# A change to a kernel

A Trainium2 kernel in Tile for eight cores. Each change is traced through the code before it is run; then its result is given, and at the end why.

## The inputs

From the reference program:

~~~python
D_MODEL = 1024
BATCH = 1
SEQ = 256
DEPTH = 2
N_HEADS = 16
HEAD_DIM = D_MODEL // N_HEADS
ROPE_THETA = 10000.0
NORM_EPS = 1e-6
PLE_DIM = 256
N_MIXERS = 2
N_MOBA_LAYERS = (DEPTH + 1) // 2
N_NSA_LAYERS = DEPTH // 2
NEG_INF = -1e30
FORCE_SCORE = 1e30
MOBA_BLOCK = 256
MOBA_TOPK = 3
MOBA_Q_CHUNK = 16
MOBA_IN = 4 * D_MODEL
NSA_KV_GROUPS = 4
NSA_HEADS_PER_GROUP = N_HEADS // NSA_KV_GROUPS
NSA_KV_DIM = NSA_KV_GROUPS * HEAD_DIM
NSA_N_BRANCH = 3
CMP_LEN = 32
CMP_STRIDE = 16
CMP_HIDDEN = 4 * HEAD_DIM
SEL_BLOCK = 64
SEL_TOPN = 16
WINDOW = 512
NSA_Q_CHUNK = 64
NSA_IN = D_MODEL + 2 * NSA_N_BRANCH * NSA_KV_DIM + NSA_N_BRANCH * N_HEADS + D_MODEL
kernel_name = "hybrid_moba_nsa_gated_ple_trunk"
_drawn_inputs = setup_float32
def setup_float32(seed: int = 0) -> dict:
    key = jax.random.key(0)
    ks = jax.random.split(key, 17)
    f32 = jnp.float32
    def nrm(k, shape, scale):
        return jax.random.normal(k, shape, f32) * scale
    def gain(k, shape):
        return 1.0 + 0.01 * jax.random.normal(k, shape, f32)
    return {
        "x": nrm(ks[0], (BATCH, SEQ, D_MODEL), 1.0),
        "p": nrm(ks[1], (DEPTH, BATCH, SEQ, PLE_DIM), 1.0),
        "norm_gain": gain(ks[2], (DEPTH, D_MODEL)),
        "moba_w_in": nrm(ks[3], (N_MOBA_LAYERS, D_MODEL, MOBA_IN), D_MODEL ** -0.5),
        "moba_q_gain": gain(ks[4], (N_MOBA_LAYERS, HEAD_DIM)),
        "moba_k_gain": gain(ks[5], (N_MOBA_LAYERS, HEAD_DIM)),
        "moba_w_out": nrm(ks[6], (N_MOBA_LAYERS, D_MODEL, D_MODEL), D_MODEL ** -0.5),
        "nsa_w_in": nrm(ks[7], (N_NSA_LAYERS, D_MODEL, NSA_IN), D_MODEL ** -0.5),
        "nsa_q_gain": gain(ks[8], (N_NSA_LAYERS, HEAD_DIM)),
        "nsa_k_gain": gain(ks[9], (N_NSA_LAYERS, NSA_N_BRANCH, HEAD_DIM)),
        "nsa_cmp_pe": nrm(ks[10], (N_NSA_LAYERS, 2, CMP_LEN, HEAD_DIM), 0.1),
        "nsa_cmp_w1": nrm(ks[11], (N_NSA_LAYERS, 2, CMP_LEN * HEAD_DIM, CMP_HIDDEN), (CMP_LEN * HEAD_DIM) ** -0.5),
        "nsa_cmp_w2": nrm(ks[12], (N_NSA_LAYERS, 2, CMP_HIDDEN, HEAD_DIM), CMP_HIDDEN ** -0.5),
        "nsa_w_out": nrm(ks[13], (N_NSA_LAYERS, D_MODEL, D_MODEL), D_MODEL ** -0.5),
        "ple_w_proj": nrm(ks[14], (DEPTH, PLE_DIM, D_MODEL), PLE_DIM ** -0.5),
        "ple_gate_gain": gain(ks[15], (DEPTH, D_MODEL)),
        "ple_w_gate": nrm(ks[16], (DEPTH, D_MODEL, D_MODEL), D_MODEL ** -0.5),
    }
def setup_float32(seed=0):
    import zlib
    import numpy as np
    out = dict(_drawn_inputs(seed))
    spreads = {}
    factors = {'norm_gain': 8.0,
     'moba_q_gain': 8.0,
     'moba_k_gain': 8.0,
     'nsa_q_gain': 8.0,
     'nsa_k_gain': 8.0,
     'nsa_cmp_pe': 3.937,
     'ple_gate_gain': 8.0}
    for name, (base, spread) in spreads.items():
        noise = np.random.default_rng([zlib.crc32(name.encode()), seed]).standard_normal(out[name].shape)
        drawn = base * np.exp(spread * noise) if base else spread * noise
        out[name] = __import__('jax').numpy.asarray(drawn.astype(out[name].dtype))
    for name, factor in factors.items():
        out[name] = (out[name] * factor).astype(out[name].dtype)
    return out
def setup_inputs():
    return {k: jnp.asarray(v).astype(jnp.bfloat16) for k, v in setup_float32(0).items()}
~~~

## The kernel

This version passes the check below. Parts that the changes do not touch are left out, as marked.

~~~python
import einops
import numpy as np
import ml_dtypes
import concourse.bass as bass
from concourse import mybir
BF = mybir.dt.bfloat16
F16 = mybir.dt.float16
F32 = mybir.dt.float32
ALU = mybir.AluOpType
ACTF = mybir.ActivationFunctionType
AX = mybir.AxisListType
ENG = mybir.EngineType
GROUP = [list(range(8))]
EPS = 1e-6
NEG = -1e30
SIG_MIN = -40.0
def input_shard_spec():
    return {}
def _constants():
# ... lines 20 to 33 left out
    ident = np.eye(128, dtype=np.float32)
# ... lines 35 to 40 left out
    cbf = np.concatenate([ident, caus, cneg.reshape(128, 32), np.ones((128, 128)), (np.arange(128)[:, None] >= 31)], 1)
    return (rope.reshape(128, 256), np.ascontiguousarray(ropec.reshape(128, 30), np.float32), cbf.astype(ml_dtypes.bfloat16))
class View:
    def __init__(self, buf, idx, chain):
        self.buf, self.idx, self.chain = buf, idx, chain
    def _next(self, idx, step):
        return View(self.buf, idx, self.chain + (step,))
    def __getitem__(self, key):
        k = key if isinstance(key, tuple) else (key,)
        first = k[0]
        rows = self.idx.shape[0]
        a = 0 if first.start is None else first.start // 32
        b = rows if first.stop is None else -(-first.stop // 32)
        return self._next(self.idx[(slice(a, b),) + k[1:]], ("get", key))
    def rearrange(self, pattern, **sizes):
        return self._next(einops.rearrange(self.idx, pattern, **sizes), ("rearrange", pattern, sizes))
    def unsqueeze(self, axis):
        return self._next(np.expand_dims(self.idx, axis), ("unsqueeze", axis))
# ... lines 59 to 64 stand in the diff
            if step[0] == "get":
# ... lines 66 to 71 stand in the diff
                ap = ap.to_broadcast(step[1])
        return ap
    @property
    def width(self):
        return int(np.prod(self.idx.shape[1:]))
class Buf:
    def __init__(self, plan, shape, dtype, name, psum):
        self.plan, self.shape, self.dtype, self.name, self.psum = plan, shape, dtype, name, psum
        rows = -(-shape[0] // 32)
        self.idx = np.arange(rows * int(np.prod(shape[1:]))).reshape([rows] + list(shape[1:]))
        self.size = self.idx.size
        self.tile, self.bank, self.left = None, None, 0
        self.hist = []
    def __getitem__(self, key):
        return View(self, self.idx, ())[key]
    def real(self):
        if self.tile is None:
            pool = self.plan.psum_pool if self.psum else self.plan.sbuf_pool
            self.plan.n_tiles += 1
            kw = {"tag": f"bank{self.bank}"} if self.psum else {}
# ... lines 92 to 98 stand in the diff
    def __init__(self, nc, sbuf_pool, psum_pool, banks):
        self.nc, self.sbuf_pool, self.psum_pool, self.banks = nc, sbuf_pool, psum_pool, banks
        self.ops, self.bufs, self.n_tiles = [], [], 0
        self.fence = {}
    def buf(self, shape, dtype, name, psum=False):
        b = Buf(self, list(shape), dtype, name, psum)
        self.bufs.append(b)
        return b
    def add(self, eng, emit, dur, writes, reads, dma=0.0, gated=True, name="", after=()):
        op = Op()
# ... lines 109 to 114 stand in the diff
            for v in vs:
                b = v.buf
                op.views.append((b, w))
                if b.psum:
                    mask = np.unique(v.idx // (b.size // b.idx.shape[0]))
                    key = np.zeros(4, bool)
                    key[mask] = True
                else:
                    key = np.zeros(b.size, bool)
                    key[v.idx.ravel()] = True
                keep = []
                for o, ow, ok in b.hist:
                    if o is op:
                        keep.append((o, ow, ok))
                        continue
                    if (w or ow) and (ok & key).any():
                        raw = ow and not w
                        op.deps[o.idx] = op.deps.get(o.idx, False) or raw
                        if w and not (ok & ~key).any():
                            continue
                    keep.append((o, ow, ok))
                keep.append((op, w, key))
                b.hist = keep
        self.ops.append(op)
        return op
# ... lines 140 to 155 left out
    def schedule(self):
        ops = self.ops
        for op in ops:
            for d in op.deps:
                ops[d].succ.append(op)
            op.ndep = len(op.deps)
            for b in {id(b): b for b, _ in op.views if b.psum}.values():
                b.left += 1
        for op in reversed(ops):
            op.prio = op.dur + op.dma + max((self.lag(op, s) + s.prio for s in op.succ), default=0.0) + op.extra
        ready = [op for op in ops if op.ndep == 0]
        free = {}
# ... lines 168 to 171 left out
        rt = {}
        def ready_at(op):
            t = 0.0
            for d in op.deps:
                a = ops[d]
                t = max(t, a.end + self.lag(a, op))
            return t
        for op in ready:
            rt[op.idx] = ready_at(op)
        while ready:
# ... lines 182 to 187 stand in the diff
                    if not banks:
                        continue
                    t = max(t, min(bank_free[k] for k in banks) + 0.2)
                if op.dma and op.eng == "SP" and op.gated:
                    t = max(t, dma_free - (1.3 if t < 17.0 else 0.8))
                hold.setdefault(op.eng, []).append((t, -op.prio, op))
            pick = None
            for eng, lst in hold.items():
                t0 = min(x[0] for x in lst)
                cand = min((x for x in lst if x[0] <= t0 + 0.03), key=lambda x: x[1])
                better = [x for x in lst if x[0] < cand[0] + cand[2].dur * 0.7 and -x[1] > cand[2].prio + 1.0]
                if better:
                    cand = min(better, key=lambda x: x[1])
# ... lines 201 to 203 left out
            t, _, op = pick
            for b, _ in op.views:
                if b.psum and b.bank is None:
                    k = min(banks, key=lambda k: bank_free[k])
# ... lines 208 to 212 left out
            if op.dma:
                d0 = max(t + op.dur + (0.35 if op.eng == "POOL" else 0.9), dma_free)
                dma_free = d0 + op.dma
                op.end = dma_free
            for b in {id(b): b for b, _ in op.views if b.psum}.values():
                b.left -= 1
                if b.left == 0:
                    banks.append(b.bank)
                    bank_free[b.bank] = op.end
            order.append(op)
            ready.remove(op)
            for s in op.succ:
                s.ndep -= 1
                if s.ndep == 0:
                    rt[s.idx] = ready_at(s)
                    ready.append(s)
        order.sort(key=lambda o: (o.start, o.idx))
        return order
def width(args, kw):
    for k in ("in_", "in0"):
        v = kw.get(k)
        if isinstance(v, View):
            return v.width
    return kw["out"].width if "out" in kw else args[0].width
# ... lines 237 to 262 stand in the diff
    return (0.1 if method == "activation" else 0.05) + width(args, kw) / 1150.0 + (0.09 if "accum_out" in kw else 0.0)
def fast16(args, kw):
    return all(v.buf.dtype != F32 and not v.buf.psum for v in list(args) + list(kw.values()) if isinstance(v, View) and v.width > 4)
def cost_dve(method, args, kw):
    n = width(args, kw)
    if fast16(args, kw):
        return 0.07 + n * (0.0003 if method in ("tensor_scalar", "tensor_copy", "memset") else 0.00052)
    return 0.07 + n * 0.00104
def cost_pool(method, args, kw):
    n = width(args, kw)
    return 0.1 + n * (0.001 if method in ("tensor_copy", "memset") else 0.0021 if n < 600 else 0.0018)
# ... lines 274 to 278 left out
def _kernel(tc, ins, outs, es):
# ... lines 280 to 286 left out
    plan = Plan(nc, es.enter_context(tc.sbuf_pool(name="wp", bufs=1)), es.enter_context(tc.psum_pool(name="pb", bufs=1)), 7)
    V, S = Engine(plan, "DVE", nc.vector, cost_dve), Engine(plan, "ACT", nc.scalar, cost_act)
    G, T = Engine(plan, "POOL", nc.gpsimd, cost_pool), Engine(plan, "PE", nc.tensor, cost_pe)
    def sb(shape, dtype, name):
        return plan.buf(shape, dtype, name)
    def ps(shape, dtype, name):
        return plan.buf(shape, dtype, name, psum=True)
    fill = plan.psum_pool.tile([128, 256], F32, name="fill", tag="bank7")
    def load(dst, in_, run=512, eng="SP", gated=True, after=()):
        q = {"SP": nc.sync, "ACT": nc.scalar, "POOL": nc.gpsimd}[eng]
        size = dst.width * dst.buf.shape[0] * (4 if dst.buf.dtype == F32 else 2)
        dur = {"SP": 0.06, "ACT": 0.7, "POOL": 0.53}[eng]
        def emit():
            q.dma_start(out=dst.resolve(), in_=in_() if callable(in_) else in_)
# ... lines 301 to 304 left out
    TS = [slice(0, 128), slice(128, 256)]
# ... lines 306 to 315 left out
        o_.extra = 1000.0 - k_
    ident = cbf[:, 0:128]
    caus = cbf[:, 128:256]
    cneg = cbf[:, 256:288].rearrange("p (t n) -> p t n", t=2)
    ones = cbf[:, 288:416]
# ... lines 321 to 330 left out
    core_op.extra = 600.0
    def own_cols(src, base=0, n=128):
# ... lines 333 to 345 left out
    xc = sb([128, 2, 128], BF, name="xc")
    wo, wpj, wg = [], [], []
    for l in range(2):
        wo.append(sb([128, 8, 128], BF, name=f"wo{l}"))
        wpj.append(sb([128, 2, 128], BF, name=f"wpj{l}"))
        wg.append(sb([128, 8, 128], BF, name=f"wg{l}"))
    def cols(dst, src, half=False):
# ... lines 353 to 376 left out
    for dst, src in ((384, 0), (448, 1)):
# ... lines 378 to 380 left out
    for dst, src in ((128, 2), (192, 4), (256, 3), (320, 5)):
        load(w1[:, :, dst:dst + 64], group_cols(wn, 1024 + 256 * src), run=128, after=[core_op])
    load(wzg[:, :, 128:134], own_cols(wn, 2560, 6), run=12, after=[core_op])
    for c in (0, 4):
        load(wzg[:, c:c + 4, 0:128], own_cols(wn[:, c:c + 4], 2608), run=256, after=[core_op])
# ... lines 386 to 398 left out
    cols(wpj[1], ins["ple_w_proj"][1])
    cols(wo[1], ins["nsa_w_out"][0], True)
    cols(wg[1], ins["ple_w_gate"][1], True)
    pw = sb([128, 512], BF, name="pw")
    V.memset(pw[:], 0.0).extra = 900.0
    epsc = sb([128, 2], F32, name="epsc")
    V.memset(epsc[:], EPS)
    onesf = sb([128, 128], F32, name="onesf")
# ... lines 407 to 412 stand in the diff
    def sigm(o, a):
        S.activation(out=o, in_=a, func=ACTF.Exp, scale=-1.0)
        S.activation(out=o, in_=o, func=ACTF.Ln, bias=1.0)
        S.activation(out=o, in_=o, func=ACTF.Exp, scale=-1.0)
    gps = ps([128, 16], BF, name="gps")
    T.transpose(gps[:], gr[:, 0], ident[0:16, 0:16])
    gT = sb([128, 32], F32, name="gT")
    V.tensor_copy(out=gT[:, 0:16], in_=gps[:])
    id16 = sb([128, 128], F16, name="id16")
    V.tensor_copy(out=id16[:], in_=ident)
    ex = sb([128, 2], F32, name="ex")
    def xstat(t):
        junk = sb([128, 1024], BF, name=f"junk{t}")
        S.activation(out=junk[:], in_=xr[:, t], func=ACTF.Square, accum_out=ex[:, t:t + 1])
    xstat(0)
    hi = sb([128, 8, 256], F16, name="hi")
    lo = sb([128, 8, 256], F16, name="lo")
    groups = [(0,), (1, 2), (3, 4), (5, 6), (7,)]
    xts = []
    for cs_ in groups:
        xt = ps([128, 2, 256], BF, name="xt")
        for i, c in enumerate(cs_):
# ... lines 435 to 445 left out
    V.tensor_copy(out=gT[:, 16:32], in_=gps2[:])
    def tables(name, gl):
        tb = sb([128, 2, 2, len(gl), 64], F32, name=name)
        for h, gi in enumerate(gl):
# ... lines 450 to 454 left out
            G.tensor_tensor(out=tb[:, 0, :, h], in0=rope[:, :, 0], in1=g_(slice(0, 64)), op=ALU.mult)
            G.tensor_tensor(out=tb[:, 1, :, h, 0:32], in0=rope[:, :, 1, 0:32], in1=g_(slice(32, 64)), op=ALU.mult)
            G.tensor_tensor(out=tb[:, 1, :, h, 32:64], in0=rope[:, :, 1, 32:64], in1=g_(slice(0, 32)), op=ALU.mult)
        return tb
    G.tensor_scalar(out=hg[:, 0], in0=hg[:, 0], scalar1=0.125, scalar2=None, op0=ALU.mult)
    tab0 = tables("tab0", [0, 0, 1, 1])
    qkv = [ps([128, 256], F32, name=f"qk{t}") for t in range(2)]
    for c in range(8):
        for t in range(2):
            wqk = w0[:, c, 0:2].rearrange("p j n -> p (j n)")
            T.matmul(qkv[t][:], lhsT=hi[:, c, TS[t]], rhs=wqk, start=(c == 0), stop=False)
            T.matmul(qkv[t][:], lhsT=lo[:, c, TS[t]], rhs=wqk, start=False, stop=(c == 7))
    rx = sb([128, 2], F32, name="rx")
    epsx = sb([128, 2], F32, name="epsx")
    V.tensor_scalar(out=epsx[:], in0=ex[:], scalar1=EPS / 1024, scalar2=EPS * EPS, op0=ALU.mult, op1=ALU.add)
    rv = sb([128, 2], F32, name="rv")
    rxo = sb([128, 2], F32, name="rxo")
    class NR:
        def __init__(self, src, eps_ap, A, B, nh, np_):
            self.eps, self.A, self.B, self.nh, self.np = eps_ap, A, B, nh, np_
            self.x = sb([128, 4, 64], F32, name="nrx")[0:np_, 0:nh]
            self.sq = sb([128, 4, 64], F32, name="nrs")[0:np_, 0:nh]
# ... lines 477 to 490 stand in the diff
            rsq(self.ss, self.ss, 1.0 / 64, self.eps)
        def add(self):
            V.tensor_tensor(out=self.u1, in0=self.u1, in1=self.u2, op=ALU.add)
        def scaled(self, out):
            V.tensor_tensor(out=out, in0=self.u1, in1=self.ss.unsqueeze(2).to_broadcast([self.np, self.nh, 64]), op=ALU.mult)
    v0 = sb([128, 2, 128], F16, name="v0")
    qT = sb([128, 2, 256], F16, name="qT")
    kT = sb([128, 2, 2, 256], F16, name="kT")
    nr0, cat0 = [None] * 2, [None] * 2
    def nr0_make(t):
        nr0[t] = NR(qkv[t][:, 0:256].rearrange("p (h d) -> p h d", d=64), epsx[:, t:t + 1], tab0[:, 0, t], tab0[:, 1, t], 4, 128)
        cat0[t] = sb([128, 4, 3, 64], F16, name="cat")
    us0 = [None] * 2
# ... lines 504 to 510 stand in the diff
        V.tensor_copy(out=cat[:, 2:4, 2], in_=cat[:, 2:4, 0])
    def qk_T(t):
        cat = cat0[t]
        ptq = ps([128, 2, 128], F16, name="ptq")
        ptk = ps([128, 4, 128], F16, name="ptk")
        for h in range(2):
            T.transpose(ptq[:, h], cat[:, h, 0:2].rearrange("p a d -> p (a d)"), id16[:])
# ... lines 518 to 525 stand in the diff
        n = (t + 1) * 128
        s_ = ps([128, 2, 256], F32, name="s0")
        for h in range(2):
            T.matmul(s_[:, h, 0:n], lhsT=qT[:, h, TS[t]], rhs=kT[:, h, 0, 0:n], start=True, stop=False)
            T.matmul(s_[:, h, 0:n], lhsT=qT[:, h, TS[t]], rhs=kT[:, h, 1, 0:n], start=False, stop=False)
            T.matmul(s_[:, h, TS[t]], lhsT=ident, rhs=caus, start=False, stop=True)
        V.tensor_reduce(out=nmx[:, 2 * t:2 * t + 2], in_=s_[:, :, 0:n], axis=AX.X, op=ALU.max, negate=True)
        return s_
    def exps0(t, s_):
        n = (t + 1) * 128
        P = sb([128, 2, 256], F16, name="P")
        for h in range(2):
            i = 2 * t + h
            S.activation(out=P[:, h, 0:n], in_=s_[:, h, 0:n], func=ACTF.Exp, bias=nmx[:, i:i + 1], accum_out=den[:, i:i + 1])
        return P
    def probs_T(t, P, name):
        pt = ps([128, 2, 2, 128], F16, name="ptP")
        for h in range(2):
            for kb in range(t + 1):
                T.transpose(pt[:, h, kb], P[:, h, kb * 128:(kb + 1) * 128], id16[:])
# ... lines 546 to 552 stand in the diff
        for h in range(2):
            for kb in range(t + 1):
# ... lines 555 to 562 stand in the diff
    def open_cx():
        state["cc"] = cx.enter_context(tc.collective(replica_groups=GROUP, shared_outs=[b.real()[:] for b in oall + xall + [hall, fin]], sems=12))
    cx_op = plan.add("POOL", open_cx, 0.2, [], [], name="open")
    cx_op.extra = 500.0
    nsem = [0]
    def gather(dst, src, first=0.0):
        k = nsem[0]
        nsem[0] += 1
        def emit():
            cc = state["cc"]
# ... lines 573 to 644 stand in the diff
            return hg[:, gi, s_].unsqueeze(1).to_broadcast([128, 2, s_.stop - s_.start])
        V.tensor_tensor(out=tab1[:, 0, :, h], in0=rope[:, :, 0], in1=g_(slice(0, 64)), op=ALU.mult)
        V.tensor_tensor(out=tab1[:, 1, :, h, 0:32], in0=rope[:, :, 1, 0:32], in1=g_(slice(32, 64)), op=ALU.mult)
        V.tensor_tensor(out=tab1[:, 1, :, h, 32:64], in0=rope[:, :, 1, 32:64], in1=g_(slice(0, 32)), op=ALU.mult)
    peT = sb([128, 2, 16], BF, name="peT")
    wk2 = sb([128, 2, 2, 2, 64], BF, name="wk2")
    AT = sb([128, 2, 15], F32, name="AT")
    def prep_cmp():
        pep = ps([128, 32], BF, name="pep")
        T.transpose(pep[:], per[:], ident[0:32, 0:32])
        V.tensor_copy(out=peT[:].rearrange("p k i -> p (k i)"), in_=pep[:])
        for o_ in range(2):
            G.tensor_copy(out=wk2[:, :, 0, o_], in_=cw2[:, 0])
            G.tensor_copy(out=wk2[:, :, 1, o_, 0:32], in_=cw2[:, 0, :, 32:64])
            G.tensor_copy(out=wk2[:, :, 1, o_, 32:64], in_=cw2[:, 0, :, 0:32])
        G.tensor_tensor(out=AT[:], in0=ropec[:], in1=gk[:].unsqueeze(2).to_broadcast([128, 2, 15]), op=ALU.mult)
    vz = [None] * 2
    zs = sb([128, 2, 2, 128], F32, name="zs")
    ogt = [sb([128, 2, 128], F16, name=f"ogt{l}") for l in range(2)]
    ogT = [sb([128, 2, 128], F16, name=f"ogT{l}") for l in range(2)]
    def vzproj(t):
        vz[t] = ps([128, 256], F32, name="vz")
# ... lines 667 to 677 stand in the diff
            V.scalar_tensor_tensor(out=ogt[0][:, t, hs], in0=o[:, h], scalar=den[:, 2 * t + h:2 * t + h + 1], in1=zs[:, t, 0, hs], op0=ALU.mult, op1=ALU.mult)
# ... lines 679 to 685 stand in the diff
    nr0_make(0)
    a0 = nr0[0]
    a0.square()
    a0.cosm()
    nr0_make(1)
    a1 = nr0[1]
    a1.rot(G)
    a1.cosm(G)
    a0.red()
    a1.square()
    a0.rot(V)
    a0.rstd()
    a0.add()
# ... lines 699 to 703 left out
    a1.add()
    qk_T(0)
    rsq(rx[:], ex[:], 1.0 / 1024, epsc[:, 0:1])
    V.tensor_scalar(out=rv[:], in0=rx[:], scalar1=1.0 / 8, scalar2=None, op0=ALU.mult)
    nr0_scale(1)
    scale_w(G, wgs[0][:], wg[0][:], 16, 128)
# ... lines 710 to 715 left out
    pt0 = probs_T(0, P0, "PT")
    PT0 = probs_out(0, pt0, "PT")
    rden(0)
    s1 = scores0(1)
    z_gate(0)
    vz_out(1)
    o0 = pv0(0, PT0)
    z_gate(1)
# ... lines 724 to 746 stand in the diff
    scale_w1(6, 8)
    ga1 = gate_act(0, 1, gs1)
    table1(2, 4)
    x2_out(1, ga1)
    G.tensor_copy(out=tab1[:, :, :, 1], in_=tab1[:, :, :, 0])
    table1(3, 5)
    scale_w(G, wzgs[:], wzg[:], 8, 134)
    rc = sb([128, 2], F32, name="rc")
    rcv = sb([128, 2], F32, name="rcv")
    eps1 = sb([128, 2], F32, name="eps1")
    k1T = sb([128, 2, 256], F16, name="k1T")
    v1 = sb([128, 2, 2, 64], F16, name="v1")
# ... lines 759 to 790 stand in the diff
        cat = sb([128, 5, 64], F16, name="cat1")
        nr.scaled(cat[:, 0:4])
        V.tensor_copy(out=cat[:, 4], in_=cat[:, 2])
        pt = ps([128, 3, 128], F16, name="pt1")
# ... lines 795 to 816 stand in the diff
        for h in range(2):
            T.matmul(s_[:, h, 0:n], lhsT=q1z[:, h, TS[t]], rhs=k1T[:, (br + h) % 2, 0:n], start=True, stop=False)
            T.matmul(s_[:, h, TS[t]], lhsT=ident, rhs=caus, start=False, stop=True)
        V.tensor_reduce(out=nmx[:, 2 * br:2 * br + 2], in_=s_[:, :, 0:n], axis=AX.X, op=ALU.max, negate=True)
        return s_
    def exps1(t, br, s_, nmx, den, P):
        n = (t + 1) * 128
        for h in range(2):
            i = 2 * br + h
            S.activation(out=P[:, h, 0:n], in_=s_[:, h, 0:n], func=ACTF.Exp, bias=nmx[:, i:i + 1], accum_out=den[:, i:i + 1])
    hps = [None, None]
    def hidden_pe(kv):
        hps[kv] = ps([128, 2, 15], F32, name="hp")
# ... lines 830 to 832 left out
    def hidden(kv):
        for a in range(2):
            for i in range(16):
                n0 = i // 8
                T.matmul(hps[kv][:, a], lhsT=cw1[:, kv, i, a * 128:(a + 1) * 128], rhs=E[:, kv, n0:n0 + 15, i % 8], start=False, stop=(a == 1 and i == 15))
# ... lines 838 to 840 left out
        S.activation(out=ht[:], in_=hp[:], func=ACTF.Square, scale=0.044715 ** 0.5)
        V.scalar_tensor_tensor(out=ht[:], in0=ht[:], scalar=1.0, in1=hp[:], op0=ALU.add, op1=ALU.mult)
        V.tensor_scalar(out=ht[:], in0=ht[:], scalar1=2 * 0.7978845608028654, scalar2=SIG_MIN, op0=ALU.mult, op1=ALU.max)
        S.activation(out=ht[:], in_=ht[:], func=ACTF.Exp, scale=-1.0)
        V.tensor_scalar(out=ht[:], in0=ht[:], scalar1=1.0, scalar2=None, op0=ALU.add)
        V.reciprocal(out=ht[:], in_=ht[:])
        hd = sb([128, 2, 15], F16, name="hd")
        V.tensor_tensor(out=hd[:], in0=hp[:], in1=ht[:], op=ALU.mult)
# ... lines 849 to 857 left out
        S.activation(out=sqk[:], in_=ck[0:64, 0], func=ACTF.Square)
        u = sb([128, 2, 15], F32, name="uc")
        V.tensor_tensor(out=u[:], in0=ck[:], in1=AT[:], op=ALU.mult)
        V.tensor_tensor(out=kcT[:], in0=u[:, 0], in1=u[:, 1], op=ALU.add)
# ... lines 862 to 869 left out
        S.activation(out=vcc[0:15], in_=ckv[0:15], func=ACTF.Copy, scale=1.0 / 8)
# ... lines 871 to 877 left out
    PcT = sb([16, 2, 2, 128], F16, name="PcT")
# ... lines 879 to 881 left out
    def coef(t):
        V.tensor_copy(out=den1[t][:, :, 0], in_=dc[:, 2 * t:2 * t + 2])
        V.tensor_copy(out=den1[t][:, :, 1:3], in_=denw[t][:].rearrange("p (b h) -> p h b", b=2))
        V.reciprocal(out=den1[t][:], in_=den1[t][:])
        V.tensor_tensor(out=cf[t][:], in0=den1[t][:], in1=sg[:, t, 128:134].rearrange("p (h b) -> p h b", b=3), op=ALU.mult)
        if t == 0:
            V.tensor_scalar(out=cf[t][:, :, 0], in0=cf[t][:, :, 0], scalar1=valid0, scalar2=None, op0=ALU.mult)
    Pcs = sb([128, 2, 2, 15], F32, name="Pcs")
    mc = sb([128, 4], F32, name="mc")
    def cmp_scores():
        scp = ps([128, 4, 15], F32, name="scp")
        for t in range(2):
            for h in range(2):
                T.matmul(scp[:, 2 * t + h], lhsT=q1z[:, h, TS[t]], rhs=kcT[:], start=True, stop=False)
                T.matmul(scp[:, 2 * t + h], lhsT=ident, rhs=cneg[:, t, 0:15], start=False, stop=True)
        return scp
    def cmp_soft(scp):
        sc = Pcs[:].rearrange("p t h n -> p (t h) n")
        V.tensor_tensor(out=sc, in0=scp[:], in1=rsc[:].unsqueeze(1).to_broadcast([128, 4, 15]), op=ALU.mult)
        V.tensor_reduce(out=mc[:], in_=sc, axis=AX.X, op=ALU.max)
        V.tensor_tensor(out=sc, in0=sc, in1=mc[:].unsqueeze(2).to_broadcast([128, 4, 15]), op=ALU.subtract)
        S.activation(out=Pc[:, :, :, 0:15], in_=Pcs[:], func=ACTF.Exp)
        V.tensor_reduce(out=dc[:], in_=Pc[:, :, :, 0:15].rearrange("p t h n -> p (t h) n"), axis=AX.X, op=ALU.add)
    ptcs = [None, None]
    def cmp_T(t):
# ... lines 907 to 913 stand in the diff
            for h in range(2):
                for kb in range(t + 1):
                    T.matmul(o[:, 1 + br, h], lhsT=PTt[t][br][:, h, kb], rhs=v1[:, kb, br], start=(kb == 0), stop=(kb == t))
        return o
    def pv1_cmp(t, o):
        for h in range(2):
            T.matmul(o[:, 0, h], lhsT=PcT[0:15, t, h], rhs=vcc[0:15], start=True, stop=True)
    def og1(t, o):
        for br in range(3):
            for h in range(2):
                if br == 0:
                    V.tensor_scalar(out=oacc[t][:, h], in0=o[:, br, h], scalar1=cf[t][:, h, br:br + 1], scalar2=None, op0=ALU.mult)
# ... lines 926 to 937 stand in the diff
    b0.square()
    b0.cosm()
    b0.red()
    b0.rstd()
    kvcmp(0, st_0)
    b0.add()
    vals1(0, q1_0)
    zg1(0, zp_0)
    qk1(0, b0)
# ... lines 947 to 953 stand in the diff
    b1 = nr1_make(1, q1_1)
    b1.rot(G)
    b1.square()
    hidden(0)
    zp_1 = proj1_c(1)
    b1.cosm()
# ... lines 960 to 963 left out
    b1.add()
# ... lines 965 to 994 left out
    send_o(1, 0)
    pte = probs_T(1, P1t[1][1], "PT1b")
    PTt[1][1] = probs_out(1, pte, "PT1b")
    coef(1)
    o_1 = pv1_main(1)
    pv1_cmp(1, o_1)
# ... lines 1001 to 1022 stand in the diff
    x4_out(1, ga1)
    plan.issue(nc, fill, pw)
    cx.close()
    for t in range(2):
        nc.sync.dma_start(out=outv[:, t], in_=fin[:, t].rearrange("p r n -> p (r n)").resolve())
~~~

## The check

Each version is built for the chip and then run in the instruction-level simulator with its race detector on. The run must end, and the outputs must be finite and agree with the reference within bounds. A version can fail by a data race, a semaphore race, a deadlock, NaN or inf, wrong values, a read of memory that it has not written, or a refusal by the build. The simulator fills memory that was never written with NaN and refuses most reads of bytes that still belong to an earlier tile. Tile gives a tile its slot at its first write; tiles of one tag take their slots in the order in which the code first writes them, while other ready work may be reordered; a deadlock over slots is found when the kernel is built. The race detector takes semaphore waits and drains, with what follows from them, as order. Queue order serves between TensorE's matmuls and transposes, except in the row-tile case below; on another engine it does not order a compute instruction's write after an earlier compute instruction's read, whatever the distance. It also counts as data races, when nothing orders them, two engines on one PSUM bank and 32-partition quadrant, reads included; two matmuls from different row tiles of one tiling mode into one bank and quadrant; and two Pool instructions in which different Q7 cores both read or both write the same 16 partitions, the cores being counted from each operand's start partition. A wait on an engine's compute instruction covers its earlier compute instructions. Most reads of SBUF or PSUM bytes last written under another tensor's name are refused, padding included.

## Change 1, to the kernel above

~~~diff
--- before.py
+++ after.py
@@ -59,6 +59,8 @@
     def to_broadcast(self, shape):
         full = (self.idx.shape[0],) + tuple(shape[1:])
         return self._next(np.broadcast_to(self.idx, full), ("to_broadcast", shape))
+    def bitcast(self, dtype):
+        return self._next(self.idx, ("bitcast", dtype))
     def resolve(self):
         ap = self.buf.real()
         for step in self.chain:
@@ -66,6 +68,8 @@
                 ap = ap[step[1]]
             elif step[0] == "rearrange":
                 ap = ap.rearrange(step[1], **step[2])
+            elif step[0] == "bitcast":
+                ap = ap.bitcast(step[1])
             elif step[0] == "unsqueeze":
                 ap = ap.unsqueeze(step[1])
             else:
@@ -92,7 +96,7 @@
             self.tile = pool.tile(self.shape, self.dtype, name=f"{self.name}_{self.plan.n_tiles}", **kw)
         return self.tile
 class Op:
-    __slots__ = ("eng", "emit", "dur", "deps", "succ", "prio", "start", "end", "views", "dma", "idx", "gated", "name", "gate", "ndep", "extra")
+    __slots__ = ("eng", "emit", "dur", "deps", "succ", "prio", "start", "end", "views", "dma", "idx", "gated", "name", "gate", "ndep", "extra", "alts")
 FILL = 0.8
 HOP = {"PE": 0.2, "ACT": 0.15, "DVE": 0.15, "POOL": 0.15, "SP": 0.0}
 class Plan:
@@ -109,6 +113,7 @@
         op.eng, op.emit, op.dur, op.dma, op.gated, op.name = eng, emit, dur, dma, gated, name
         op.idx, op.succ, op.deps, op.gate, op.extra = len(self.ops), [], {}, None, 0.0
         op.views = []
+        op.alts = [(eng, emit, dur)]
         for a in after:
             op.deps[a.idx] = True
         for vs, w in ((writes, True), (reads, False)):
@@ -182,6 +187,8 @@
             best = None
             hold = {}
             for op in ready:
+                if len(op.alts) > 1:
+                    op.eng, op.emit, op.dur = min(op.alts, key=lambda a: max(rt[op.idx], free.get(a[0], 0.0)) + a[2])
                 t = max(rt[op.idx], free.get(op.eng, 0.0))
                 need = [b for b, _ in op.views if b.psum and b.bank is None]
                 if need:
@@ -237,26 +244,35 @@
 class Engine:
     def __init__(self, plan, name, real, cost):
         self.plan, self.name, self.real, self.cost = plan, name, real, cost
+    def prepare(self, method, args, kw):
+        writes, reads = [], []
+        for i, a in enumerate(args):
+            if isinstance(a, View):
+                (writes if i == 0 else reads).append(a)
+        for k, a in kw.items():
+            if isinstance(a, View):
+                (writes if k in ("out", "accum_out") else reads).append(a)
+        fn = getattr(self.real, method)
+        def res(a):
+            return a.resolve() if isinstance(a, View) else a
+        def emit():
+            return fn(*[res(a) for a in args], **{k: res(a) for k, a in kw.items()})
+        return emit, self.cost(method, args, kw), writes, reads
     def __getattr__(self, method):
         def call(*args, **kw):
-            after = kw.pop("after", ())
-            writes, reads = [], []
-            for i, a in enumerate(args):
-                if isinstance(a, View):
-                    (writes if i == 0 else reads).append(a)
-            for k, a in kw.items():
-                if isinstance(a, View):
-                    (writes if k in ("out", "accum_out") else reads).append(a)
-            fn = getattr(self.real, method)
-            def res(a):
-                return a.resolve() if isinstance(a, View) else a
-            def emit():
-                return fn(*[res(a) for a in args], **{k: res(a) for k, a in kw.items()})
-            return self.plan.add(self.name, emit, self.cost(method, args, kw), writes, reads, name=f"{method}:{writes[0].buf.name if writes else ''}", after=after)
+            emit, cost, writes, reads = self.prepare(method, args, kw)
+            return self.plan.add(self.name, emit, cost, writes, reads, name=f"{method}:{writes[0].buf.name if writes else ''}")
         return call
+def either(*calls):
+    eng, method, kw = calls[0]
+    op = getattr(eng, method)(**kw)
+    for eng, method, kw in calls[1:]:
+        emit, cost, _, _ = eng.prepare(method, (), kw)
+        op.alts.append((eng.name, emit, cost))
+    return op
 def cost_pe(method, args, kw):
     n = kw["rhs"].width if "rhs" in kw else 128
-    return max(0.03, n * 0.00062)
+    return max(0.018, n * 0.00062)
 def cost_act(method, args, kw):
     if method == "preload_act_table_set":
         return 1.28
@@ -407,6 +423,15 @@
     V.memset(onesf[:], 1.0)
     q1z = sb([128, 2, 256], F16, name="q1z")
     V.memset(q1z[:], 0.0)
+    def copy(out, in_):
+        return either((S, "copy", dict(out=out, in_=in_)), (V, "tensor_copy", dict(out=out, in_=in_)))
+    def scaled_copy(out, in_, scale):
+        return either((S, "activation", dict(out=out, in_=in_, func=ACTF.Copy, scale=scale)), (V, "tensor_scalar", dict(out=out, in0=in_, scalar1=scale, scalar2=None, op0=ALU.mult)))
+    def mul(out, in0, in1):
+        kw = dict(out=out, in0=in0, in1=in1, op=ALU.mult)
+        return either((V, "tensor_tensor", kw), (G, "tensor_tensor", kw))
+    def square(out, in_):
+        return either((S, "activation", dict(out=out, in_=in_, func=ACTF.Square)), (V, "tensor_tensor", dict(out=out, in0=in_, in1=in_, op=ALU.mult)))
     def rsq(o, i, scale, bias):
         S.activation(out=o, in_=i, func=ACTF.Ln, scale=scale, bias=bias)
         S.activation(out=o, in_=o, func=ACTF.Exp, scale=-0.5)
@@ -477,14 +502,14 @@
             self.ss = sb([128, 4], F32, name="nrss")[0:np_, 0:nh]
             self.u1 = sb([128, 4, 64], F32, name="nru1")[0:np_, 0:nh]
             self.u2 = sb([128, 4, 64], F32, name="nru2")[0:np_, 0:nh]
-            S.copy(out=self.x, in_=src)
+            copy(self.x, src)
         def square(self):
-            S.activation(out=self.sq, in_=self.x, func=ACTF.Square)
+            square(self.sq, self.x)
         def rot(self, eng):
-            eng.tensor_tensor(out=self.u2[:, :, 0:32], in0=self.x[:, :, 32:64], in1=self.B[:, :, 0:32], op=ALU.mult)
-            eng.tensor_tensor(out=self.u2[:, :, 32:64], in0=self.x[:, :, 0:32], in1=self.B[:, :, 32:64], op=ALU.mult)
-        def cosm(self, eng=V):
-            eng.tensor_tensor(out=self.u1, in0=self.x, in1=self.A, op=ALU.mult)
+            mul(self.u2[:, :, 0:32], self.x[:, :, 32:64], self.B[:, :, 0:32])
+            mul(self.u2[:, :, 32:64], self.x[:, :, 0:32], self.B[:, :, 32:64])
+        def cosm(self, eng=None):
+            mul(self.u1, self.x, self.A)
         def red(self):
             V.tensor_reduce(out=self.ss, in_=self.sq, axis=AX.X, op=ALU.add)
         def rstd(self):
@@ -504,7 +529,7 @@
     def nr0_scale(t):
         us0[t] = sb([128, 4, 64], F32, name="us0")
         nr0[t].scaled(us0[t][:])
-        S.copy(out=cat0[t][:, :, 0], in_=us0[t][:])
+        copy(cat0[t][:, :, 0], us0[t][:])
     def nr0_low(t):
         cat = cat0[t]
         V.tensor_tensor(out=cat[:, :, 1], in0=us0[t][:], in1=cat[:, :, 0], op=ALU.subtract)
@@ -518,8 +543,8 @@
         for h in range(2):
             T.transpose(ptk[:, 2 * h], cat[:, 2 + h, 0:2].rearrange("p a d -> p (a d)"), id16[:])
             T.transpose(ptk[:, 2 * h + 1], cat[:, 2 + h, 1:3].rearrange("p a d -> p (a d)"), id16[:])
-        S.copy(out=qT[:, :, TS[t]], in_=ptq[:])
-        V.tensor_copy(out=kT[:, :, :, TS[t]], in_=ptk[:].rearrange("p (h a) n -> p h a n", a=2))
+        copy(qT[:, :, TS[t]], ptq[:])
+        copy(kT[:, :, :, TS[t]], ptk[:].rearrange("p (h a) n -> p h a n", a=2))
     nmx = sb([128, 4], F32, name="nmx0")
     den = sb([128, 4], F32, name="den0")
     def scores0(t):
@@ -546,7 +571,8 @@
         return pt
     def probs_out(t, pt, name):
         PT = sb([128, 2, 2, 128], F16, name=name)
-        S.copy(out=PT[:, :, 0:t + 1], in_=pt[:, :, 0:t + 1])
+        for h in range(2):
+            copy(PT[:, h, 0:t + 1], pt[:, h, 0:t + 1])
         return PT
     def pv0(t, PT):
         o = ps([128, 2, 64], F32, name="o0")
@@ -555,8 +581,8 @@
                 T.matmul(o[:, h], lhsT=PT[:, h, kb], rhs=v0[:, kb, h * 64:(h + 1) * 64], start=(kb == 0), stop=(kb == t))
         return o
     oall = [sb([128, 8, 256], F16, name=f"oall{l}") for l in range(2)]
-    xall = [sb([128, 8, 256], F16, name=f"xall{l}") for l in range(2)]
-    hall = sb([128, 8, 256], F16, name="hall")
+    xall = [sb([128, 2, 8, 130], F16, name=f"xall{l}") for l in range(2)]
+    hall = sb([128, 2, 8, 130], F16, name="hall")
     fin = sb([128, 2, 8, 128], BF, name="fin")
     cx = ExitStack()
     state = {}
@@ -573,72 +599,71 @@
             inc = cc.remote_dma_broadcast_einops(dst.resolve(), src.resolve(), remote_sem=cc.sems[k], repeat="R p f -> S p R f")
             cc.wait_inc(cc.sems[k], inc, acquire=[dst.resolve()])
         plan.add("POOL", emit, 0.1, [dst], [src], dma=0.73, name="gather:" + dst.buf.name, after=[cx_op]).extra = first
-    xcp = ps([128, 256], BF, name="xcp")
-    for t in range(2):
-        T.transpose(xcp[:, TS[t]], xc[:, t], ident)
-    xT = sb([128, 256], F32, name="xT")
     pT = sb([128, 2, 2, 256], BF, name="pT")
-    pp = sb([128, 2, 256], F32, name="pp")
+    pp = sb([128, 2, 2, 128], F32, name="pp")
     def proj(l):
         pTp = ps([128, 2, 256], BF, name="pTp")
         for a in range(2):
             for t in range(2):
                 T.transpose(pTp[:, a, TS[t]], pr[:, 2 * l + t, a * 128:(a + 1) * 128], ident)
-        S.copy(out=pT[:, l], in_=pTp[:])
-        pj = ps([128, 256], F32, name="pj")
-        for a in range(2):
-            T.matmul(pj[:], lhsT=wpj[l][:, a], rhs=pT[:, l, a], start=(a == 0), stop=(a == 1))
-        S.copy(out=pp[:, l], in_=pj[:])
+        copy(pT[:, l], pTp[:])
+        pj = ps([128, 2, 128], F32, name="pj")
+        for t in range(2):
+            for a in range(2):
+                T.matmul(pj[:, t], lhsT=pT[:, l, a, TS[t]], rhs=wpj[l][:, a], start=(a == 0), stop=(a == 1))
+        copy(pp[:, l], pj[:])
     wgs = [sb([128, 8, 128], F16, name=f"wgs{l}") for l in range(2)]
     def scale_w(eng, dst, src, gcol, n):
         for c in range(0, 8, 2):
             eng.tensor_tensor(out=dst[:, c:c + 2], in0=src[:, c:c + 2], in1=gT[:, gcol + c:gcol + c + 2].unsqueeze(2).to_broadcast([128, 2, n]), op=ALU.mult)
-    def out_proj(l, t, xT, x1, x1h):
+    def send_cols(dst, rows):
+        pay = sb([128, 130], F16, name="pay")
+        stat = sb([128, 1], F32, name="stat")
+        junk = sb([128, 128], F16, name="sqj")
+        S.activation(out=junk[:], in_=rows, func=ACTF.Square, accum_out=stat[:])
+        V.tensor_copy(out=pay[:, 128:129].bitcast(BF), in_=stat[:])
+        V.tensor_tensor(out=pay[:, 129:130].bitcast(BF), in0=stat[:], in1=pay[:, 128:129].bitcast(BF), op=ALU.subtract)
+        p_ = ps([128, 128], F16, name="colp")
+        T.transpose(p_[:], rows, id16[:])
+        copy(pay[:, 0:128], p_[:])
+        gather(dst, pay[:])
+    def out_proj(l, t, xin, x1, x1h):
         yps = ps([128, 128], F32, name="yps")
         for r in range(8):
-            T.matmul(yps[:], lhsT=wo[l][:, r], rhs=oall[l][:, r, TS[t]], start=(r == 0), stop=(r == 7))
-        V.scalar_tensor_tensor(out=x1h[:, TS[t]], in0=yps[:], scalar=8.0, in1=xT[:, TS[t]], op0=ALU.mult, op1=ALU.add)
-        gather(xall[l][:, :, TS[t]], x1h[:, TS[t]])
-        return yps
-    def keep_x1(t, yps, xT, x1):
-        V.scalar_tensor_tensor(out=x1[:, TS[t]], in0=yps[:], scalar=8.0, in1=xT[:, TS[t]], op0=ALU.mult, op1=ALU.add)
-    def squares(src, t):
-        sq = sb([128, 8, 128], BF, name="sqx")
-        V.tensor_tensor(out=sq[:, 0:5], in0=src[:, 0:5, TS[t]], in1=src[:, 0:5, TS[t]], op=ALU.mult)
-        S.activation(out=sq[:, 5:8], in_=src[:, 5:8, TS[t]], func=ACTF.Square)
-        return sq
+            T.matmul(yps[:], lhsT=oall[l][:, r, TS[t]], rhs=wo[l][:, r], start=(r == 0), stop=(r == 7))
+        V.scalar_tensor_tensor(out=x1h[:, t], in0=yps[:], scalar=8.0, in1=xin[:, t], op0=ALU.mult, op1=ALU.add)
+        send_cols(xall[l][:, t], x1h[:, t])
+        V.scalar_tensor_tensor(out=x1[:, t], in0=yps[:], scalar=8.0, in1=xin[:, t], op0=ALU.mult, op1=ALU.add)
+    def sumsq(src, t):
+        ss = sb([128, 1], F32, name="ss")
+        V.tensor_reduce(out=ss[:], in_=src[:, t, :, 128:130].bitcast(BF), axis=AX.XY, op=ALU.add)
+        return ss
     def gate_mm(l, t):
-        sq = squares(xall[l], t)
         gt = ps([128, 128], F32, name="gtp")
         for c in range(8):
-            T.matmul(gt[:], lhsT=wgs[l][:, c], rhs=xall[l][:, c, TS[t]], start=(c == 0), stop=(c == 7))
-        sr = ps([128, 128], F32, name="sr")
-        for c in range(8):
-            T.matmul(sr[:], lhsT=ones, rhs=sq[:, c], start=(c == 0), stop=(c == 7))
-        return gt, sr
+            T.matmul(gt[:], lhsT=xall[l][:, t, c, 0:128], rhs=wgs[l][:, c], start=(c == 0), stop=(c == 7))
+        return gt, sumsq(xall[l], t)
     def gate_act(l, t, gs):
-        gt, sr = gs
-        rs = sb([128, 128], F32, name="rsr")
-        rsq(rs[:], sr[:], 1.0 / 1024, epsc[:, 0:1])
+        gt, ss = gs
+        rsq(ss[:], ss[:], 1.0 / 1024, epsc[:, 0:1])
         ga = sb([128, 128], F32, name="ga")
-        V.tensor_tensor(out=ga[:], in0=gt[:], in1=rs[:], op=ALU.mult)
-        V.tensor_scalar(out=ga[:], in0=ga[:], scalar1=SIG_MIN, scalar2=None, op0=ALU.max)
+        V.tensor_scalar(out=ga[:], in0=gt[:], scalar1=ss[:], scalar2=SIG_MIN, op0=ALU.mult, op1=ALU.max)
         sigm(ga[:], ga[:])
-        V.tensor_tensor(out=ga[:], in0=ga[:], in1=pp[:, l, TS[t]], op=ALU.mult)
+        V.tensor_tensor(out=ga[:], in0=ga[:], in1=pp[:, l, t], op=ALU.mult)
         return ga
-    x1a = sb([128, 256], F32, name="x1a")
-    x1h = sb([128, 256], F16, name="x1h")
-    x2 = sb([128, 256], F32, name="x2")
-    x2h = sb([128, 256], F16, name="x2h")
+    x1a = sb([128, 2, 128], F32, name="x1a")
+    x1h = sb([128, 2, 128], F16, name="x1h")
+    x2 = sb([128, 2, 128], F32, name="x2")
+    x2h = sb([128, 2, 128], F16, name="x2h")
     w1s = sb([128, 8, 512], F16, name="w1s")
     wzgs = sb([128, 8, 134], F16, name="wzgs")
     def scale_w1(c0, c1):
         for c in range(c0, c1):
             V.tensor_scalar(out=w1s[:, c], in0=w1[:, c], scalar1=gT[:, 8 + c:9 + c], scalar2=None, op0=ALU.mult)
     def x2_out(t, ga):
-        V.tensor_tensor(out=x2h[:, TS[t]], in0=ga[:], in1=x1a[:, TS[t]], op=ALU.add)
-        gather(hall[:, :, TS[t]], x2h[:, TS[t]])
-        V.tensor_tensor(out=x2[:, TS[t]], in0=ga[:], in1=x1a[:, TS[t]], op=ALU.add)
+        V.tensor_tensor(out=x2h[:, t], in0=ga[:], in1=x1a[:, t], op=ALU.add)
+        send_cols(hall[:, t], x2h[:, t])
+        V.tensor_tensor(out=x2[:, t], in0=ga[:], in1=x1a[:, t], op=ALU.add)
     tab1 = sb([128, 2, 2, 4, 64], F32, name="tab1")
     def table1(h, gi):
         def g_(s_):
@@ -667,11 +692,11 @@
         for c in range(8):
             T.matmul(vz[t][:], lhsT=hi[:, c, TS[t]], rhs=w0[:, c, 2:4].rearrange("p j n -> p (j n)"), start=(c == 0), stop=(c == 7))
     def vz_out(t):
-        S.activation(out=v0[:, t], in_=vz[t][:, 0:128], func=ACTF.Copy, scale=rv[:, t:t + 1])
+        scaled_copy(v0[:, t], vz[t][:, 0:128], rv[:, t:t + 1])
         V.tensor_scalar(out=zs[:, t, 0], in0=vz[t][:, 128:256], scalar1=rx[:, t:t + 1], scalar2=SIG_MIN, op0=ALU.mult, op1=ALU.max)
     def z_gate(t):
         sigm(zs[:, t, 1], zs[:, t, 0])
-        G.tensor_tensor(out=zs[:, t, 0], in0=zs[:, t, 0], in1=zs[:, t, 1], op=ALU.mult)
+        mul(zs[:, t, 0], zs[:, t, 0], zs[:, t, 1])
     def og0(t, o):
         for h in range(2):
             hs = slice(h * 64, (h + 1) * 64)
@@ -679,7 +704,7 @@
     def send_o(l, t):
         p_ = ps([128, 128], F16, name="ogp")
         T.transpose(p_[:], ogt[l][:, t], id16[:])
-        S.copy(out=ogT[l][:, t], in_=p_[:])
+        copy(ogT[l][:, t], p_[:])
         gather(oall[l][:, :, TS[t]], ogT[l][:, t])
     def rden(t):
         V.reciprocal(out=den[:, 2 * t:2 * t + 2], in_=den[:, 2 * t:2 * t + 2])
@@ -724,23 +749,20 @@
     og0(0, o0)
     P1 = exps0(1, s1)
     send_o(0, 0)
-    S.copy(out=xT[:], in_=xcp[:])
     pt1 = probs_T(1, P1, "PT")
     PT1 = probs_out(1, pt1, "PT")
     rden(1)
-    y0 = out_proj(0, 0, xT, x1a, x1h)
+    out_proj(0, 0, xc, x1a, x1h)
     o1 = pv0(1, PT1)
     og0(1, o1)
     send_o(0, 1)
-    keep_x1(0, y0, xT, x1a)
     proj(0)
     scale_w1(0, 4)
     V.tensor_scalar(out=hg[:, 2], in0=hg[:, 2], scalar1=0.125, scalar2=None, op0=ALU.mult)
     table1(0, 2)
     gs0 = gate_mm(0, 0)
-    y1 = out_proj(0, 1, xT, x1a, x1h)
+    out_proj(0, 1, xc, x1a, x1h)
     ga0 = gate_act(0, 0, gs0)
-    keep_x1(1, y1, xT, x1a)
     scale_w1(4, 6)
     gs1 = gate_mm(0, 1)
     x2_out(0, ga0)
@@ -759,32 +781,30 @@
     zg = sb([128, 2, 134], F32, name="zg")
     sg = sb([128, 2, 134], F32, name="sg")
     def proj1_a(t):
-        sq = squares(hall, t)
-        st = ps([128, 129], F32, name="st")
+        st = ps([128, 128], F32, name="st")
         for c in range(8):
-            T.matmul(st[:, 1:129], lhsT=hall[:, c, TS[t]], rhs=w1s[:, c, 384:512], start=(c == 0), stop=(c == 7))
-        for c in range(8):
-            T.matmul(st[:, 0:1], lhsT=sq[:, c], rhs=ones[:, 0:1], start=(c == 0), stop=(c == 7))
+            T.matmul(st[:], lhsT=hall[:, t, c, 0:128], rhs=w1s[:, c, 384:512], start=(c == 0), stop=(c == 7))
         return st
     def proj1_b(t):
         q1 = ps([128, 384], F32, name="q1")
         for c in range(8):
-            T.matmul(q1[:], lhsT=hall[:, c, TS[t]], rhs=w1s[:, c, 0:384], start=(c == 0), stop=(c == 7))
+            T.matmul(q1[:], lhsT=hall[:, t, c, 0:128], rhs=w1s[:, c, 0:384], start=(c == 0), stop=(c == 7))
         return q1
     def proj1_c(t):
         st = ps([128, 134], F32, name="zgp")
         for c in range(8):
-            T.matmul(st[:, 0:134], lhsT=hall[:, c, TS[t]], rhs=wzgs[:, c], start=(c == 0), stop=(c == 7))
+            T.matmul(st[:, 0:134], lhsT=hall[:, t, c, 0:128], rhs=wzgs[:, c], start=(c == 0), stop=(c == 7))
         return st
-    def stat1(t, st):
-        V.tensor_scalar(out=eps1[:, t:t + 1], in0=st[:, 0:1], scalar1=EPS / 1024, scalar2=EPS * EPS, op0=ALU.mult, op1=ALU.add)
-        rsq(rc[:, t:t + 1], st[:, 0:1], 1.0 / 1024, epsc[:, 0:1])
+    def stat1(t):
+        ss = sumsq(hall, t)
+        V.tensor_scalar(out=eps1[:, t:t + 1], in0=ss[:], scalar1=EPS / 1024, scalar2=EPS * EPS, op0=ALU.mult, op1=ALU.add)
+        rsq(rc[:, t:t + 1], ss[:], 1.0 / 1024, epsc[:, 0:1])
         V.tensor_scalar(out=rcv[:, t:t + 1], in0=rc[:, t:t + 1], scalar1=1.0 / 8, scalar2=None, op0=ALU.mult)
     def zg1(t, st):
         V.tensor_scalar(out=zg[:, t], in0=st[:, 0:134], scalar1=rc[:, t:t + 1], scalar2=SIG_MIN, op0=ALU.mult, op1=ALU.max)
     def gate1(t):
         sigm(sg[:, t], zg[:, t])
-        G.tensor_tensor(out=zg[:, t, 0:128], in0=zg[:, t, 0:128], in1=sg[:, t, 0:128], op=ALU.mult)
+        mul(zg[:, t, 0:128], zg[:, t, 0:128], sg[:, t, 0:128])
     def nr1_make(t, q1):
         return NR(q1[:, 0:256].rearrange("p (h d) -> p h d", d=64), eps1[:, t:t + 1], tab1[:, 0, t], tab1[:, 1, t], 4, 128)
     def qk1(t, nr):
@@ -795,22 +815,22 @@
         for k_ in range(3):
             o_ = (0, 2, 3)[k_]
             T.transpose(pt[:, k_], cat[:, o_:o_ + 2].rearrange("p a d -> p (a d)"), id16[:])
-        S.copy(out=q1z[0:64, 0, TS[t]], in_=pt[0:64, 0])
-        S.copy(out=q1z[64:128, 1, TS[t]], in_=pt[64:128, 0])
-        S.copy(out=k1T[:, :, TS[t]], in_=pt[:, 1:3])
+        copy(q1z[0:64, 0, TS[t]], pt[0:64, 0])
+        copy(q1z[64:128, 1, TS[t]], pt[64:128, 0])
+        copy(k1T[:, :, TS[t]], pt[:, 1:3])
     E = sb([128, 2, 16, 8], F16, name="E")
     def vals1(t, q1):
-        S.activation(out=v1[:, t].rearrange("p a b -> p (a b)"), in_=q1[:, 256:384], func=ACTF.Copy, scale=rcv[:, t:t + 1])
+        scaled_copy(v1[:, t].rearrange("p a b -> p (a b)"), q1[:, 256:384], rcv[:, t:t + 1])
     def kvcmp(t, st):
         kd = sb([128, 2, 2, 64], F16, name="kd")
-        S.activation(out=kd[:, :, 0], in_=st[:, 1:129].rearrange("p (k d) -> p k d", k=2), func=ACTF.Copy, scale=rc[:, t:t + 1])
-        V.tensor_copy(out=kd[:, :, 1], in_=kd[:, :, 0])
+        scaled_copy(kd[:, :, 0], st[:].rearrange("p (k d) -> p k d", k=2), rc[:, t:t + 1])
+        copy(kd[:, :, 1], kd[:, :, 0])
         pk = ps([128, 2, 64, 2], F16, name="pk")
         for k_ in range(2):
             T.transpose(pk[:, k_].rearrange("p m a -> p (m a)"), kd[:, k_].rearrange("p a d -> p (a d)"), id16[:])
-        for a, cp in ((0, V.tensor_copy), (1, S.copy)):
+        for a in range(2):
             pq = slice(a * 64, (a + 1) * 64)
-            cp(out=E[pq, :, 8 * t:8 * t + 8], in_=pk[pq, :, :, a].rearrange("p k (n i) -> p k n i", i=8))
+            copy(E[pq, :, 8 * t:8 * t + 8], pk[pq, :, :, a].rearrange("p k (n i) -> p k n i", i=8))
     def scores1(t, br, nmx):
         n = (t + 1) * 128
         s_ = ps([128, 2, 256], F32, name="s1")
@@ -907,7 +927,7 @@
         ptc = ps([16, 2, 128], F16, name="ptc")
         for h in range(2):
             T.transpose(ptc[0:15, h], Pc[:, t, h, 0:15], id16[:])
-        S.copy(out=PcT[0:15, t], in_=ptc[0:15])
+        copy(PcT[0:15, t], ptc[0:15])
     def pv1_main(t):
         o = ps([128, 3, 2, 64], F32, name="o1")
         for br in range(2):
@@ -926,12 +946,12 @@
                 else:
                     V.scalar_tensor_tensor(out=oacc[t][:, h], in0=o[:, br, h], scalar=cf[t][:, h, br:br + 1], in1=oacc[t][:, h], op0=ALU.mult, op1=ALU.add)
         V.tensor_tensor(out=ogt[1][:, t], in0=oacc[t][:].rearrange("p h d -> p (h d)"), in1=zg[:, t, 0:128], op=ALU.mult)
-    x3 = sb([128, 256], F32, name="x3")
-    x3h = sb([128, 256], F16, name="x3h")
+    x3 = sb([128, 2, 128], F32, name="x3")
+    x3h = sb([128, 2, 128], F16, name="x3h")
     prep_cmp()
     st_0 = proj1_a(0)
     q1_0 = proj1_b(0)
-    stat1(0, st_0)
+    stat1(0)
     zp_0 = proj1_c(0)
     b0 = nr1_make(0, q1_0)
     b0.rot(G)
@@ -947,7 +967,7 @@
     hidden_pe(0)
     st_1 = proj1_a(1)
     q1_1 = proj1_b(1)
-    stat1(1, st_1)
+    stat1(1)
     s00 = scores1(0, 0, nmx1[0])
     gate1(0)
     kvcmp(1, st_1)
@@ -1001,22 +1021,16 @@
     og1(1, o_1)
     send_o(1, 1)
     scale_w(G, wgs[1][:], wg[1][:], 24, 128)
-    x4 = sb([128, 256], BF, name="x4")
-    xrow = sb([128, 2, 128], BF, name="xrow")
+    x4 = sb([128, 2, 128], BF, name="x4")
     outv = out[0].rearrange("(t p) n -> p t n", p=128)
     def x4_out(t, ga):
-        V.tensor_tensor(out=x4[:, TS[t]], in0=ga[:], in1=x3[:, TS[t]], op=ALU.add)
-        xp = ps([128, 128], BF, name="xp")
-        T.transpose(xp[:], x4[:, TS[t]], ident)
-        S.copy(out=xrow[:, t], in_=xp[:])
-        gather(fin[:, t], xrow[:, t])
-    y0 = out_proj(1, 0, x2, x3, x3h)
+        V.tensor_tensor(out=x4[:, t], in0=ga[:], in1=x3[:, t], op=ALU.add)
+        gather(fin[:, t], x4[:, t])
+    out_proj(1, 0, x2, x3, x3h)
     proj(1)
-    keep_x1(0, y0, x2, x3)
     gs0 = gate_mm(1, 0)
-    y1 = out_proj(1, 1, x2, x3, x3h)
+    out_proj(1, 1, x2, x3, x3h)
     ga0 = gate_act(1, 0, gs0)
-    keep_x1(1, y1, x2, x3)
     gs1 = gate_mm(1, 1)
     x4_out(0, ga0)
     ga1 = gate_act(1, 1, gs1)
~~~

### Trace

1. The diff in order.
   - `View` gains `bitcast`, replayed in `resolve`.
   - `Op` gains `alts`, and `schedule` picks an engine among them.
   - `Engine.prepare` is split out, `either` is added, and `cost_pe` has a lower floor.
   - New helpers `copy`, `scaled_copy`, `mul`, `square` replace fixed-engine calls in NR, q/k, probs, vz, gates, E and PcT.
   - `xall` and `hall` become [128,2,8,130] F16.
   - `xT`, `xcp`, `keep_x1`, `squares`, `sr`, `xrow` and `xp` go.
   - `send_cols` adds `pay`, `stat`, `sqj` and PSUM `colp`.
   - `out_proj`, `proj`, `gate_mm` and the `x*` buffers turn to token rows.
   - `proj1_a/b/c` and `stat1` follow; `st` loses its column 0.

2. Does an alternative engine miss a dependency? `op.views` comes from `calls[0]`, and each alternative has the same out and inputs, so `deps` is the same set. `op.emit` is replaced before the pick and the instruction is then traced normally, so Tile derives waits from the engine really used.

3. Can Pool receive PSUM? Only `mul` names `G`. Its operands are `self.x`, `self.A`, `self.B`, `self.u1/u2`, `zs`, `sg` and `zg`, all from `sb`. `copy` and `scaled_copy` name S and V, which may read PSUM. `self.x` is filled from PSUM by `copy(self.x, src)`. All `mul` operands start at partition 0, so Q7 cores keep the same 16 partitions.

4. Operand rules for the V variants: `scaled_copy(v0[:, t], vz[t][:, 0:128], rv[:, t:t + 1])` becomes a `tensor_scalar` with one PSUM input and an F32 [128,1] scalar. `square` on V reads one SBUF tensor twice, with equal start quadrants. The copies into `q1z[64:128,...]` and `E[64:128]` have input and output both at 64.

5. PSUM groups. `pj[:, t]` holds two groups in one bank: t0a0, t0a1, t1a0, t1a1. Could the scheduler interleave them? For PSUM the key is per 32-row quadrant, so all four writes conflict and stay in program order. The second `first_mm` clears bits but not data, and group 0 is complete, so its values remain.

6. Layout. `yps = oall[:, r, TS[t]].T @ wo[:, r]` is [token, own column]. `xin` is `xc[:, t]`, whose old transpose into `xT` shows that its rows are tokens. `T.transpose(p_[:], rows, id16[:])` gives [column, token] into `pay[:, 0:128]`, which is what `lhsT=xall[l][:, t, c, 0:128]` needs: K columns, M tokens. `gt` is [token, n]; `ss` is [token, 1]; `pp[:, l, t]` is [token, n] from `lhsT=pT[:, l, a, TS[t]]`. `x4[:, t]` goes straight to `fin`, the same shape that `xrow` had.

7. The two statistic columns. `pay[:, 128:129].bitcast(BF)` holds hi and 129 holds stat minus hi. Partition p means token p there. The gather source [128,130] under `"R p f -> S p R f"` fills [128,8,130], equal to `xall[l][:, t]`. `sumsq` reads [128,8,2] as BF and reduces XY into F32 `ss`, giving 16 terms per token, the whole sum of squares. Could a bf16 pattern look like an fp16 NaN? That needs bits of 0x7C00 or more, a value near 2^121, which no sum here approaches. All 130 columns are written before the gather, whose view covers the full `pay`; element keys in `hist` record all three writers.

8. The matmul `st[:]` is now 128 wide, and `kvcmp` reads `st[:].rearrange("p (k d) -> p k d", k=2)`, 2 × 64. `stat1` no longer reads `st` but takes `sumsq(hall, t)`. `rc` and `eps1` get the same quantities as before.

9. Space: `sqx` (2 KiB per instance) and `rsr` are gone; `pay` (260 bytes), `sqj` (256) and small statistics come; `xall` and `hall` grow by 64 bytes each. Growth is negative.

10. Ranges. `junk = sb([128, 128], F16, name="sqj")` receives `Square` of `rows`. The removed `sqx` was BF. F16 ends at 65504, so |x| above about 256 overflows. How large is x? `norm_gain` is about 8, so normalised rows have rms 8; weights of scale `D_MODEL ** -0.5` keep v and z at rms 8. `silu(z)` has rms about sqrt(32) = 5.7. With q and k gains of 8, scores q·k/8 have a spread near 64, so softmax is nearly one-hot and v is not averaged down. The gated output has rms about 45, and so has 8·`yps`. `x1h` therefore has rms 45 and a largest of 262,144 elements near 4.6 × 45 = 207, up to perhaps 235. Squares reach about 55,000: mostly inside F16, narrowly.

11. Layer 1. `x2` stays near 45, since `pp` is near 1. The NSA output sums three branches with gates sigmoid(N(0,8)), mean square 0.45. Two branches have mean square 64 and the compressed one about 32: 0.45 × 160 = 72. Times 32 gives 2304, rms 48. `x3` is then about sqrt(45² + 48²) = 66. The limit 256 is 3.9 standard deviations, a two-sided tail near 1e-4, so about 25 of 262,144 elements exceed it. `S.activation(out=junk[:], in_=rows, func=ACTF.Square, accum_out=stat[:])` would give 256² or more, up to near 303² = 92,000, into F16: inf.

12. Does the inf travel? The Trainium skill's ScalarE tables page has the accumulator add the fp32 results, so `stat` stays finite (128 × 66² is about 560,000), and nobody reads `junk`. Outputs would then be correct. The value itself still arises in an instruction's written output, on the way. Whether the F16 conversion saturates is not stated by the Trainium skill.

13. `x3h` itself, about 300, fits F16; so do `pay[:, 0:128]` and `oall`, stored at an eighth. `stat` as BF has ample range. The only narrowed result is `sqj`.

14. Weighing: layout, dependencies, banks and operand rules close. The remaining fault is the square stored in F16, expected at the layer 1 `send_cols`, certain by magnitude on every schedule. It counts if a non-finite scratch result is caught; if only outputs are tested, the version would pass. The forecast is inf on the way, with considerable doubt.

Verdict before the run: it produces NaN or inf (chance of passing: 42 in 100).

### Result

The version passed the check.

## Why change 1 passed

A near version produced NaN or inf:

~~~text
concourse.bass_interp.WorkerFailure: Worker process crashed during simulation: 1 (exit code 1), 2 (exit code 1), 3 (exit code 1), 4 (exit code 1), 5 (exit code 1), 6 (exit code 1), 7 (exit code 1), 8 (exit code 1)
Worker 1 raised bass_rust.NonfiniteError: pay_100_598 has 3 nan elements, 0.018028846153846156%
(The other workers' errors are in this exception's `raised`, and on stderr.)
~~~

From that version to this one:

~~~diff
--- before.py
+++ after.py
@@ -61,5 +61,5 @@
         return self._next(np.broadcast_to(self.idx, full), ("to_broadcast", shape))
     def bitcast(self, dtype):
-        return self._next(self.idx[..., ::2], ("bitcast", dtype))
+        return self._next(self.idx, ("bitcast", dtype))
     def resolve(self):
         ap = self.buf.real()
@@ -619,6 +619,9 @@
     def send_cols(dst, rows):
         pay = sb([128, 130], F16, name="pay")
+        stat = sb([128, 1], F32, name="stat")
         junk = sb([128, 128], F16, name="sqj")
-        S.activation(out=junk[:], in_=rows, func=ACTF.Square, accum_out=pay[:, 128:130].bitcast(F32))
+        S.activation(out=junk[:], in_=rows, func=ACTF.Square, accum_out=stat[:])
+        V.tensor_copy(out=pay[:, 128:129].bitcast(BF), in_=stat[:])
+        V.tensor_tensor(out=pay[:, 129:130].bitcast(BF), in0=stat[:], in1=pay[:, 128:129].bitcast(BF), op=ALU.subtract)
         p_ = ps([128, 128], F16, name="colp")
         T.transpose(p_[:], rows, id16[:])
@@ -634,5 +637,5 @@
     def sumsq(src, t):
         ss = sb([128, 1], F32, name="ss")
-        V.tensor_reduce(out=ss[:], in_=src[:, t, :, 128:130].bitcast(F32).rearrange("p r o -> p (r o)"), axis=AX.X, op=ALU.add)
+        V.tensor_reduce(out=ss[:], in_=src[:, t, :, 128:130].bitcast(BF), axis=AX.XY, op=ALU.add)
         return ss
     def gate_mm(l, t):
~~~

The easiest place to break is the statistic sharing `pay`, a tile declared `F16`. The near version wrote the sum of squares there as raw float32 through `pay[:, 128:130].bitcast(F32)`. The low 16 bits of a float32 are arbitrary mantissa bits. Read as fp16, they are non-finite when bits 14 to 10 are all ones, about 1 time in 32, so about 4 of 128 rows. The message says `pay_100_598 has 3 nan elements, 0.018028846153846156%`, and 3 of 128 × 130 = 16,640 is that percentage. It names the tile; that the elements lie in column 128, where the low half falls if the lower address holds the low 16 bits, is likely.

The passing version writes float32 to `stat` and splits it: `pay[:, 128:129].bitcast(BF)` takes the rounded value and `pay[:, 129:130].bitcast(BF)` the remainder. A bf16 has its eight exponent bits on top, so it looks like fp16 NaN or inf only from 2^121 in magnitude, far above any sum or remainder here. `sumsq` adds 16 bf16 terms over `AX.XY` into float32, recovering about 16 significant bits per sum.

The deciding rule, that the simulator tests most operands that an instruction or a DMA reads, and does so in the dtype of the view through which they are read, here F16 for `pay[:]` in `gather(dst, pay[:])`, agrees with the message and the code. The bytes would reach the receiver unchanged on a chip as well, but the near version there was not run.

The trace in hindsight. Step 7 asked the right question and closed it with the right bound. Steps 11 and 14 claimed more than was known, as did step 12 in saying that the value "still arises": `sb([128, 128], F16, name="sqj")` was estimated to overflow, and the estimate became the verdict. Step 12 had already found that nobody reads `junk` and that the accumulator adds fp32 results, as the ScalarE table page states, so no output depends on it. It also left open whether the conversion saturates; step 14 then called the fault certain on every schedule. The rms of 66 rests on independence and one-hot softmax, not on computed values.

The pass does not tell whether `sqj` stayed finite, saturated, or overflowed without being checked. What the printed code showed beforehand is that a discarded square cannot alter `stat`.

Step 13 is false in calling `sqj` the only narrowed result: `stat` is also narrowed, to two bf16 parts, which `sumsq` adds back.

To carry over. When a float32 statistic rides in a 16-bit payload, check which bit patterns each half can take under the dtype of each view through which the payload is read. Keep an estimated overflow in a discarded activation output apart from the accumulator result, which is added in fp32.
